# A change to a kernel

A Trainium2 kernel in Tile. Each change is traced through the code before it is run; then its result is given, and at the end why.

## The inputs

From the reference program:

~~~python
D_MODEL = 1024
BATCH = 1
SEQ = 256
DEPTH = 2
CHUNK = 64
EPS = 1e-6
CONV_CH = D_MODEL // 2
CONV_WIDTH = 31
GLA_HEADS = 4
GLA_DK = D_MODEL // 16
GLA_DV = D_MODEL // 8
GLA_GATE_RANK = 16
GLA_GATE_TAU = 16.0
FOX_HEADS = 16
FOX_HD = D_MODEL // FOX_HEADS
Q_BLOCK = 128
PEER_HEADS = 8
PEER_NKEYS = 128
PEER_N = PEER_NKEYS * PEER_NKEYS
PEER_QDIM = 256
PEER_TOPK = 16
PEER_TOKEN_BLOCK = 128
EVEN_IN = 2 * CONV_CH + 2 * GLA_HEADS * GLA_DK + 2 * GLA_HEADS * GLA_DV + GLA_GATE_RANK
ODD_IN = 3 * FOX_HEADS * FOX_HD + FOX_HEADS
DEPTH_2 = 1
N_Q_HEADS = 8
N_KV_HEADS = 2
HEAD_DIM = 64
Q_GROUP = N_Q_HEADS // N_KV_HEADS
ATT_WIDTH = N_Q_HEADS * HEAD_DIM
KV_WIDTH = N_KV_HEADS * HEAD_DIM
WINDOW = 128
ATT_BLOCK = 128
SGU_WIDTH = D_MODEL // 2
SGU_GROUPS = 8
SGU_GROUP_DIM = SGU_WIDTH // SGU_GROUPS
SGU_CHUNK = 128
N_BRANCHES = 2
IN_WIDTH = ATT_WIDTH + 2 * KV_WIDTH + 2 * SGU_WIDTH + N_BRANCHES * D_MODEL
D_FF = 256 * ((8 * D_MODEL // 3 + 255) // 256)
def setup_inputs(seed=0):
    out = dict(first_inputs(seed))
    for name, value in second_inputs(seed + 1).items():
        if name != "x":
            out[name + "_2"] = value
    return out
def setup_inputs(seed=0):
    import zlib
    import numpy as np
    out = dict(_drawn_inputs(seed))
    spreads = {}
    factors = {'ev_conv_ln_b': 4.533,
     'ev_gate_b': 2.918,
     'od_q_norm_g': 4.445,
     'od_k_norm_g': 4.658,
     'ffn_norm': 3.79,
     'q_norm_2': 8.0,
     'k_norm_2': 8.0,
     'sinks_2': 115.264,
     'sgu_norm_2': 5.371,
     'conv_b_2': 4.786,
     'b_s_2': 3.157,
     'ffn_norm_2': 2.836}
    for name, (base, spread) in spreads.items():
        noise = np.random.default_rng([zlib.crc32(name.encode()), seed]).standard_normal(out[name].shape)
        drawn = base * np.exp(spread * noise) if base else spread * noise
        out[name] = jnp.asarray(drawn.astype(out[name].dtype))
    for name, factor in factors.items():
        out[name] = (out[name] * factor).astype(out[name].dtype)
    return out
~~~

## The kernel

This version passes the check below. Parts that the changes do not touch are left out, as marked.

~~~python
from collections import deque
from contextlib import ExitStack
import numpy as np
import concourse.bass as bass
import concourse.tile as tile
from concourse import mybir
from concourse._compat import with_exitstack
F32 = mybir.dt.float32
F32R = mybir.dt.float32r
BF16 = mybir.dt.bfloat16
I32 = mybir.dt.int32
U32 = mybir.dt.uint32
AF = mybir.ActivationFunctionType
OP = mybir.AluOpType
AX = mybir.AxisListType
PSUM = bass.MemoryType.PSUM
P = 128
S = 256
D = 1024
KD = 8
EPS = 1e-6
NEG = -1e30
NFF = 22
NUP = 44
CONVW = 31
NCAND = 50
NCH = 128
# ... lines 28 to 33 stand in the diff
def _blk_t(w):
    c = w.shape[1] // P
    return w.reshape(KD, P, c, P).transpose(2, 1, 0, 3).reshape(c, P, KD * P)
def _layout_cols():
    names = [("ev_norm", 8), ("od_norm", 8), ("ffn0", 8), ("ffn1", 8), ("mix2", 8), ("ffn2", 8),
             ("convw", 4 * CONVW), ("convb", 4), ("lng", 4), ("lnb", 4), ("glag", 1),
             ("odq", 1), ("odk", 1), ("q2", 1), ("k2", 1), ("sinks", 8),
             ("cw2", 3 * NUP), ("cb2", NUP), ("fgb", 16)]
    off, at = {}, 0
    for n, w in names:
        off[n] = (at, w)
        at += w
# ... lines 46 to 53 left out
def _constants():
    i = np.arange(P)
    ident = np.eye(P, dtype=np.float32)
    ones = np.ones((P, P), np.float32)
    bd64 = (i[:, None] // 64 == i[None, :] // 64).astype(np.float32)
    upper = (i[:, None] <= i[None, :]).astype(np.float32)
    tri64 = upper * bd64 / 16.0
# ... lines 61 to 63 left out
    for half in LEVELS:
        blk = i // (2 * half)
        second = (i // half) % 2
        lm.append(((blk[:, None] == blk[None, :]) & (second[:, None] == 0) & (second[None, :] == 1)))
    lm.append(i[:, None] == i[None, :])
    lmask = np.stack(lm, 1).astype(np.float32).reshape(P, 7 * P)
# ... lines 70 to 78 left out
    return {
        "c_base": np.concatenate([ident, ones, bd64, upper, tri64, iota, causal], 1).astype(np.float32),
        "c_lmask": lmask,
# ... lines 82 to 84 left out
def _pairs():
    out = []
    for a in range(16):
        for b in range(16):
            if (a + 1) * (b + 1) <= 16:
                out.append((a, b))
    return out
assert len(_pairs()) == NCAND
def host_layout(v):
    v = {k: np.asarray(x) for k, x in v.items()}
    o = dict(_constants())
    o["xT"] = v["x"][0].reshape(S, KD, P).transpose(2, 1, 0)
# ... lines 97 to 99 left out
    parts = {
        "ev_norm": _cols(v["ev_norm_mix"][0]), "od_norm": _cols(v["od_norm_mix"][0]),
        "ffn0": _cols(v["ffn_norm"][0]), "ffn1": _cols(v["ffn_norm"][1]),
        "mix2": _cols(v["mix_norm_2"][0]), "ffn2": _cols(v["ffn_norm_2"][0]),
        "convw": v["ev_conv_w"][0].reshape(CONVW, 4, P).transpose(2, 1, 0).reshape(P, 4 * CONVW),
        "convb": _cols(v["ev_conv_b"][0]), "lng": _cols(v["ev_conv_ln_g"][0]),
        "lnb": _cols(v["ev_conv_ln_b"][0]), "glag": _cols(v["ev_gla_norm_g"][0]),
# ... lines 107 to 113 left out
    o["gw2"] = np.concatenate([v["ev_gate_w2"][0], v["ev_gate_b"]], 0)
# ... lines 115 to 118 left out
    o["glrw"] = w[:, 2560:2576].reshape(KD, P, 16).transpose(1, 0, 2).reshape(P, KD * 16)
# ... lines 120 to 126 left out
    o["fzw"] = w[:, 3072:3088].reshape(KD, P, 16).transpose(1, 0, 2).reshape(P, KD * 16)
    o["s_odd"] = np.concatenate([
        w[:, 2048:3072].reshape(KD, P, D), _blk_t(w[:, 0:1024]), _blk_t(w[:, 1024:2048]),
        _blk_t(v["od_w_out"][0])])
    for l in range(2):
        o[f"s_wq{l}"] = _blk_t(v["peer_wq"][l])
        o[f"keys{l}"] = v["peer_keys"][l].reshape(16, P, P).transpose(2, 0, 1).reshape(P, 16 * P)
        o[f"s_u{l}"] = v["peer_u"][l].reshape(P, P, KD, P).transpose(1, 3, 2, 0).reshape(NCH, P, D)
# ... lines 135 to 137 left out
    half = lambda m: m.reshape(4, P, 4, 2, P).transpose(2, 1, 3, 0, 4).reshape(4, P, D)
    ga, gb = _blk_t(w[:, 1792:2816]), _blk_t(w[:, 2816:3840])
    o["s_mix2"] = np.concatenate([
        _blk_t(w[:, 512:640]), _blk_t(w[:, 640:768]), nat(w[:, 1280:1792]), _blk_t(w[:, 0:512][:, hp]),
        _blk_t(w[:, 768:1280]), ga, gb,
        half(v["w_oa_2"][0][hp]), half(v["w_ob_2"][0]), _blk_t(v["w_out_2"][0])])
    up = _blk_t(v["w_up_2"][0])
    o["s_up"] = np.stack([up[:NFF], up[NFF:]], 1).reshape(NUP, P, D)
    o["s_down"] = (v["w_down_2"][0].reshape(NFF, P, KD, P).transpose(2, 0, 1, 3)
# ... lines 147 to 150 left out
class Background:
    def __init__(self):
        self.q = deque()
        self.credit = 0.0
    def add(self, gen):
        self.q.append(gen)
    def _one(self):
        try:
            return next(self.q[0])
        except StopIteration:
            self.q.popleft()
            return 0.0
    def run(self, ns):
        if not self.q:
            self.credit = 0.0
            return
        self.credit += ns
        while self.q and self.credit > 0:
            self.credit -= self._one()
    def drain(self):
# ... lines 171 to 176 stand in the diff
        self.raw_n, self.parts_n, self.look = raw, parts, look
        self.raws, self.split = deque(), deque()
        self.i_dma = self.i_split = self.i_use = 0
        self.n = len(aps)
    def _dma(self):
        t = self.pool.tile([P, D], F32, tag="w_raw", name="w_raw", bufs=self.raw_n)
        self.nc.sync.dma_start(t, self.aps[self.i_dma])
        self.raws.append(t)
        self.i_dma += 1
    def _split(self):
        nc = self.nc
        while self.i_dma < min(self.n, self.i_split + self.raw_n):
            self._dma()
        raw = self.raws.popleft()
        hi = self.pool.tile([P, D], F32R, tag="w_hi", name="w_hi", bufs=self.parts_n)
        lo = self.pool.tile([P, D], F32R, tag="w_lo", name="w_lo", bufs=self.parts_n)
        nc.scalar.activation(hi, raw, AF.Copy)
        nc.vector.tensor_sub(lo, raw, hi.bitcast(F32))
        self.split.append((hi, lo))
        self.i_split += 1
    def prime(self):
        while self.i_split < min(self.n, self.i_use + self.look):
            self._split()
    def get(self):
        self.i_use += 1
        while self.i_split < min(self.n, self.i_use + self.look):
# ... lines 203 to 205 left out
def body(ctx: ExitStack, tc: tile.TileContext, a, out, phases=(0, 6)):
    nc = tc.nc
    ctx.enter_context(tc.manual_schedule())
    base = ctx.enter_context(tc.tile_pool(name="base", bufs=1))
    ring = ctx.enter_context(tc.tile_pool(name="ring", bufs=1))
    psum = ctx.enter_context(tc.tile_pool(name="psum", bufs=1, space=PSUM))
    def pj(name="pj"):
        return psum.tile([P, 512], F32, tag="pj", name=name, bufs=2)
    def pa(name="pa"):
        return psum.tile([P, 512], F32, tag="pa", name=name, bufs=2)
    def acc(i, name="acc"):
        return psum.tile([P, 512], F32, tag=f"acc{i}", name=f"{name}{i}")
    xT = base.tile([P, KD, S], F32, name="xT")
    cols = base.tile([P, NCOLS], F32, name="cols")
    cb = base.tile([P, 7 * P], F32, name="cb")
    epst = base.tile([P, 1], F32, name="epst")
    nc.sync.dma_start(xT, a["xT"])
    nc.gpsimd.dma_start(cb, a["c_base"])
    nc.gpsimd.dma_start(cols, a["colp"])
    scr = base.tile([P, 1], F32, name="scr")
    nc.vector.memset(epst, EPS)
    ident, ones, bd64, upper, tri64, iota, causal = [cb[:, i * P:(i + 1) * P] for i in range(7)]
    def col(name, i=0, n=1):
        at, w = COLS[name]
        assert i + n <= w
        return cols[:, at + i:at + i + n]
    aps = []
    for name, n in STREAM:
        for i in range(n):
# ... lines 235 to 241 stand in the diff
        mm(o, l[0], r[0], start, False)
        mm(o, l[0], r[1], False, False)
        mm(o, l[1], r[0], False, stop)
    def split_to(hi, lo, src):
        nc.scalar.activation(hi, src, AF.Copy)
        nc.vector.tensor_sub(lo, src, hi.bitcast(F32))
    def new_h(pool):
        return (pool.tile([P, KD, S], F32R, name="h_hi", tag="h_hi"),
                pool.tile([P, KD, S], F32R, name="h_lo", tag="h_lo"))
    def preload(func):
        nc.scalar.activation(scr, epst, func)
    def bcast_rows(o, src):
        nc.tensor.transpose(o, src.to_broadcast([P, P]), ident)
    def norm_h(pool, gain, room=None):
        h = new_h(pool)
        if room is None:
            room = pool.tile([P, 4, S], F32, name="n_room")
        ps = pa("n_ps")
        for k in range(KD):
            sq = room[:, k % 2]
            nc.scalar.activation(sq, xT[:, k], AF.Square)
            for tb in range(2):
                mm(ps[:, tb:tb + 1], sq[:, tb * P:(tb + 1) * P], ones[:, 0:1], k == 0 and tb == 0, k == KD - 1)
        rs = base.tile([P, 2], F32, name="n_rs", tag="n_rs")
        nc.scalar.activation(rs, ps[:, 0:2], AF.Sqrt, bias=epst, scale=1.0 / D)
        nc.vector.reciprocal(rs, rs)
        rb = pa("n_rb")
        for tb in range(2):
            bcast_rows(rb[:, tb * P:(tb + 1) * P], rs[:, tb:tb + 1])
        for k in range(KD):
            t = room[:, 2 + k % 2]
# ... lines 273 to 284 stand in the diff
            mm3(o, wk, [t[:, k] for t in h], k == 0, k == KD - 1)
    def residual(n, ps):
        nc.vector.tensor_add(xT[:, n], xT[:, n], ps)
    def even():
# ... lines 289 to 359 stand in the diff
                    k = 2 * j + kk
# ... lines 361 to 485 stand in the diff
            tp = es.enter_context(tc.tile_pool(name=f"pe_t{l}", bufs=2))
            X = sp.tile([P, NCH, S], F32, name="X")
            NT = 12
            tail = X.rearrange("p c t -> p (c t)")
            cur = [NCH * S]
            def carve(n):
                cur[0] -= n
                return tail[:, cur[0]:cur[0] + n]
            qT = carve(16 * S).rearrange("p (b t) -> p b t", b=16)
            keys = carve(16 * P)
            sc = carve(32 * P).rearrange("p (b t n) -> p b t n", b=16, t=2)
            sc2 = [carve(P) for _ in range(2)]
# ... lines 498 to 514 left out
            h = norm_h(sp, f"ffn{l}", room=X[:, 0:4])
            routed = sp.tile([P, 4, S], F32, name="routed")
            e1T, ne1T, e2T, gT = [routed[:, i] for i in range(4)]
            def topk(b, tb):
                e, hd = b % 2, b // 2
                s, s2 = sc[:, b, tb], sc2[tb]
                vv, ii = v16[:, tb, e, hd], iu[:, tb, e, hd]
# ... lines 522 to 524 left out
                yield 600
                nc.vector.max_index(ii[:, 0:8], vv[:, 0:8], s)
                nc.vector.max_index(ii[:, 8:16], vv[:, 8:16], s2)
                yield 400
            def route():
                nc.vector.tensor_copy(i16.rearrange("p t e h r -> p (t e h r)"),
                                      iu.rearrange("p t e h r -> p (t e h r)"))
                nc.vector.tensor_scalar(i16[:, :, 0].rearrange("p t h r -> p t (h r)"),
                                        i16[:, :, 0].rearrange("p t h r -> p t (h r)"), 128.0, None, op0=OP.mult)
                yield 600
                for src, dst in ((v16, cand), (i16, pay)):
                    for tb in range(2):
                        d = dst[:, tb * 8:(tb + 1) * 8]
                        at = 0
                        for r in range(5):
                            nb = 16 // (r + 1)
                            nc.vector.tensor_add(d[:, :, at:at + nb], src[:, tb, 1, :, 0:nb],
                                                 src[:, tb, 0, :, r:r + 1].to_broadcast([P, 8, nb]))
                            at += nb
                        for r in range(5, 8):
                            nc.vector.tensor_add(d[:, :, at:at + 2], src[:, tb, 1, :, 0:2],
                                                 src[:, tb, 0, :, r:r + 1].to_broadcast([P, 8, 2]))
                            at += 2
                        nc.vector.tensor_add(d[:, :, at:at + 8], src[:, tb, 0, :, 8:16],
                                             src[:, tb, 1, :, 0:1].to_broadcast([P, 8, 8]))
                        assert at + 8 == NCAND
                        yield 1200
                for g in range(16):
# ... lines 553 to 558 left out
                    yield 650
                nc.vector.tensor_copy(pf, pu)
                for g in range(16):
                    eq = eqt[g % 2]
                    nc.vector.tensor_tensor(eq, iota[:, 0:NCAND].unsqueeze(1).to_broadcast([P, 16, NCAND]),
                                            pf[:, g].unsqueeze(2).to_broadcast([P, 16, NCAND]), op=OP.is_equal)
                    nc.vector.tensor_tensor(eq, eq, pay[:, g].unsqueeze(1).to_broadcast([P, 16, NCAND]), op=OP.mult)
                    nc.vector.tensor_reduce(ef[:, g], eq, axis=AX.X, op=OP.add)
                    yield 2700
                nc.vector.tensor_copy(gsum, gv[:, :, 0])
                nc.vector.tensor_sub(gv, gv, gsum.unsqueeze(2).to_broadcast([P, 16, 16]))
                nc.scalar.activation(gv, gv, AF.Exp)
                nc.vector.tensor_reduce(gsum, gv, axis=AX.X, op=OP.add)
                nc.vector.reciprocal(gsum, gsum)
                nc.vector.tensor_mul(gv, gv, gsum.unsqueeze(2).to_broadcast([P, 16, 16]))
                yield 1200
                ef2 = ef.rearrange("p g r -> p (g r)")
                nc.vector.tensor_copy(ei, ef2)
                nc.vector.tensor_single_scalar(ei, ei, 7, op=OP.arith_shift_right)
                nc.vector.tensor_copy(e1, ei)
                nc.vector.scalar_tensor_tensor(e2, e1, -128.0, ef2, op0=OP.mult, op1=OP.add)
                yield 900
                gv2 = gv.rearrange("p g r -> p (g r)")
                for src, dst in ((e1, e1T), (e2, e2T), (gv2, gT)):
                    ps = pa("rt")
                    for tb in range(2):
                        nc.tensor.transpose(ps[:, tb * P:(tb + 1) * P], src[:, tb * P:(tb + 1) * P], ident)
# ... lines 586 to 662 left out
            bg.drain()
# ... lines 664 to 684 left out
    def odd():
        with ExitStack() as es:
            sp = es.enter_context(tc.tile_pool(name="od", bufs=1))
            tp = es.enter_context(tc.tile_pool(name="od_t", bufs=2))
# ... lines 689 to 703 left out
            zab = sp.tile([P, 2, 16], F32, name="fzab")
# ... lines 705 to 708 left out
            f2 = lambda t: t.rearrange("p a b -> p (a b)")
            nc.vector.scalar_tensor_tensor(f2(lf), f2(z), 0.0, f2(zab), op0=OP.min, op1=OP.subtract)
            va = [acc(i, "va") for i in range(4)]
            vn = sp.tile([P, 2, D], F32, name="vn")
# ... lines 713 to 733 left out
            sq = sp.tile([P, 16, S], F32, name="qk_sq")
# ... lines 735 to 739 left out
            for b in range(0, 16, 2):
                ps = pa("qn_ps")
                mm(ps, bd64, sq[:, b:b + 2].rearrange("p a b -> p (a b)"), True, True)
                nc.scalar.activation(sq[:, b:b + 2].rearrange("p a b -> p (a b)"), ps, AF.Sqrt,
                                     bias=epst, scale=1.0 / 64)
# ... lines 745 to 750 left out
            for b in range(8):
                po = acc(2 + b % 2, "po")
                for e in range(2):
                    hd = 2 * b + e
                    pr = slice(e * 64, (e + 1) * 64)
# ... lines 756 to 790 left out
    def mix2():
        with ExitStack() as es:
            sp = es.enter_context(tc.tile_pool(name="m2", bufs=1))
            tp = es.enter_context(tc.tile_pool(name="m2_t", bufs=2))
# ... lines 795 to 805 left out
            f2 = lambda t: t.rearrange("p a b -> p (a b)")
            qk = sp.tile([P, 5, S], F32, name="qk")
            sq = sp.tile([P, 5, S], F32, name="qk_sq")
# ... lines 809 to 813 left out
            vn = sp.tile([P, 2, P], F32, name="vn")
# ... lines 815 to 822 left out
            for j in range(4):
                w = st.get()
                for kk in range(2):
                    k = 2 * j + kk
                    for tb in range(2):
                        hk = [t[:, k, tb * P:(tb + 1) * P] for t in h]
                        mm3(va[tb], hk, [t[:, kk * 512:(kk + 1) * 512] for t in w], k == 0, k == KD - 1)
            for b in range(4):
                ps = pj("q_ps")
                proj_t(h, ps[:, :S])
                nc.vector.tensor_copy(qk[:, b], ps[:, :S])
                nc.scalar.activation(sq[:, b], qk[:, b], AF.Square)
# ... lines 835 to 837 left out
            for b in range(4):
                ps = pj("su_ps")
                proj_t(h, ps[:, :S])
                nc.scalar.activation(su[:, b], ps[:, :S], AF.Gelu_apprx_tanh)
            ssq = sp.tile([P, 2], F32, name="ssq")
            for tb in range(2):
                t = tp.tile([P, 512], F32, name="svsq", tag="t512")
                nc.scalar.activation(t, sv[:, tb], AF.Square, accum_out=ssq[:, tb:tb + 1])
            nc.scalar.activation(ssq, ssq, AF.Sqrt, bias=epst, scale=1.0 / 512)
            for b0, n in ((0, 2), (2, 2), (4, 1)):
                ps = pa("qn_ps")
                mm(ps[:, :n * S], bd64, f2(sq[:, b0:b0 + n]), True, True)
                nc.scalar.activation(f2(sq[:, b0:b0 + n]), ps[:, :n * S], AF.Sqrt, bias=epst, scale=1.0 / 64)
            nc.vector.reciprocal(sq, sq)
            for b in range(5):
                nc.vector.scalar_tensor_tensor(qk[:, b], qk[:, b], col("q2" if b < 4 else "k2"), sq[:, b],
                                               op0=OP.mult, op1=OP.mult)
            nc.vector.tensor_scalar(qk[:, 0:4], qk[:, 0:4], 0.125, None, op0=OP.mult)
            nc.vector.reciprocal(ssq, ssq)
            for tb in range(2):
                nc.vector.scalar_tensor_tensor(sv[:, tb], sv[:, tb], ssq[:, tb:tb + 1], sgug,
                                               op0=OP.mult, op1=OP.mult)
# ... lines 860 to 862 left out
            for p in range(4):
                ps = pa("mx_ps")
                for e in range(2):
                    g = 2 * p + e
                    o = ps[e * 64:(e + 1) * 64]
                    for tb in range(2):
                        mm(o[:, tb * P:(tb + 1) * P], sv[:, tb, g * 64:(g + 1) * 64], wsT[:, g], tb == 0, False)
                        mm(o[:, tb * P:(tb + 1) * P], ones[0:1, 0:64], bs[:, g], False, True)
                nc.vector.tensor_mul(ys[:, p], ps[:, :S], su[:, p])
                split_to(yg[0][:, p], yg[1][:, p], ys[:, p])
            def attend(b):
                po = acc(2 + b % 2, "po")
                for e in range(2):
                    hd = b + 4 * e
                    pr = slice(e * 64, (e + 1) * 64)
                    lg = acc(e, "lg")
                    lt = [lg[:, 0:P], lg[:, P:P + S]]
                    for tb in range(2):
                        n = (tb + 1) * P
                        mm(lt[tb], qk[pr, b, tb * P:(tb + 1) * P], qk[pr, 4, 0:n], tb == 0, False)
                        mm(lt[tb], ident, alibi[:, hd, S - n:S], False, True)
                    mx = tp.tile([P, 6], F32, name="mx", tag="mx", bufs=4)
                    pb = tp.tile([P, 3, P], F32, name="pb", tag="pb", bufs=3)
                    for tb in range(2):
                        pbt = pb[:, 0] if tb == 0 else pb[:, 1:3].rearrange("p a b -> p (a b)")
                        nc.vector.tensor_reduce(mx[:, tb:tb + 1], lt[tb], axis=AX.X, op=OP.max)
                        nc.vector.tensor_scalar(mx[:, tb:tb + 1], mx[:, tb:tb + 1], col("sinks", hd), -1.0,
                                                op0=OP.max, op1=OP.mult)
                        nc.scalar.activation(pbt, lt[tb], AF.Exp, bias=mx[:, tb:tb + 1],
                                             accum_out=mx[:, 2 + tb:3 + tb])
                        nc.scalar.activation(mx[:, 4 + tb:5 + tb], mx[:, tb:tb + 1], AF.Exp, bias=col("sinks", hd))
                    nc.vector.tensor_add(mx[:, 2:4], mx[:, 2:4], mx[:, 4:6])
                    nc.vector.reciprocal(mx[:, 2:4], mx[:, 2:4])
                    for tb in range(2):
                        pbt = pb[:, 0] if tb == 0 else pb[:, 1:3].rearrange("p a b -> p (a b)")
                        nc.vector.tensor_scalar(pbt, pbt, mx[:, 2 + tb:3 + tb], None, op0=OP.mult)
                    pt = pa("pt")
                    for j in range(3):
                        nc.tensor.transpose(pt[:, j * P:(j + 1) * P], pb[:, j], ident)
                    pts = tp.tile([P, 3, P], F32, name="pts", tag="pts", bufs=3)
                    nc.vector.tensor_copy(pts.rearrange("p a b -> p (a b)"), pt[:, :3 * P])
                    hv = slice(e * 64, (e + 1) * 64)
                    mm(po[pr, 0:P], vn[:, 0, hv], pts[:, 0], True, True)
                    mm(po[pr, P:S], vn[:, 0, hv], pts[:, 1], False, False)
                    mm(po[pr, P:S], vn[:, 1, hv], pts[:, 2], False, True)
                split_to(ya[0][:, b], ya[1][:, b], po[:, :S])
            gt = sp.tile([P, 16, S], F32, name="gt")
            for b in range(16):
                ps = pj("g_ps")
                proj_t(h, ps[:, :S])
                nc.vector.tensor_copy(gt[:, b], ps[:, :S])
                if b % 4 == 3:
                    attend(b // 4)
            for i in range(4):
                nc.scalar.activation(f2(gt[:, 4 * i:4 * i + 4]), f2(gt[:, 4 * i:4 * i + 4]), AF.Sigmoid)
            for nm, y in (("a", ya), ("b", yg)):
                for j in range(4):
                    w = st.get()
# ... lines 921 to 927 stand in the diff
                            nc.vector.tensor_mul(gt[:, 8 + n], gt[:, 8 + n], ps[:, :S])
                            nc.vector.tensor_add(gt[:, n], gt[:, n], gt[:, 8 + n])
                            split_to(h[0][:, n], h[1][:, n], gt[:, n])
            for n in range(KD):
                ps = pj("wo")
                proj_t(h, ps[:, :S])
                residual(n, ps[:, :S])
    def mlp():
        with ExitStack() as es:
            sp = es.enter_context(tc.tile_pool(name="ml", bufs=1))
            tp = es.enter_context(tc.tile_pool(name="ml_t", bufs=2))
            h = norm_h(sp, "ffn2")
            m = (sp.tile([P, NFF, S], F32R, name="m_hi"), sp.tile([P, NFF, S], F32R, name="m_lo"))
            def conv(ps, b):
                z = tp.tile([P, S], F32, name="z", tag="z", bufs=4)
                w = lambda j: col("cw2", 3 * b + j)
                nc.scalar.activation(z, ps[:, :S], AF.Identity, scale=w(2), bias=col("cb2", b))
                for j in (1, 0):
                    s = 2 - j
                    nc.vector.scalar_tensor_tensor(z[:, s:], ps[:, :S - s], w(j), z[:, s:], op0=OP.mult, op1=OP.add)
                return z
            for i in range(NFF):
                zz = []
                for e in range(2):
                    ps = pj("up")
                    proj_t(h, ps[:, :S])
                    zz.append(conv(ps, i + e * NFF))
                sg = tp.tile([P, S], F32, name="sg", tag="sg")
                nc.scalar.activation(sg, zz[0], AF.Silu)
                nc.vector.tensor_mul(sg, sg, zz[1])
                split_to(m[0][:, i], m[1][:, i], sg)
            w = None
            for n in range(KD):
                ps = pj("dn")
                for i in range(NFF):
# ... lines 963 to 965 left out
                    mm3(ps[:, :S], [t[:, (f % 8) * P:(f % 8 + 1) * P] for t in w], [t[:, i] for t in m],
                        i == 0, i == NFF - 1)
                residual(n, ps[:, :S])
# ... lines 969 to 975 left out
def kernel(**inputs):
# ... lines 977 to 981 left out
    out = nc.dram_tensor("out_xT", (P, KD, S), F32, kind="ExternalOutput").ap()
# ... lines 983 to 987 left out
~~~

## The check

Each version is built for the chip and then run in the instruction-level simulator with its race detector on. The run must end, and the outputs must be finite and agree with the reference within bounds. A version can fail by a data race, a semaphore race, a deadlock, NaN or inf, wrong values, a read of memory that it has not written, or a refusal by the build. The simulator fills memory that was never written with NaN and refuses most reads of bytes that still belong to an earlier tile. Tile gives a tile its slot at its first write; tiles of one tag take their slots in the order in which the code first writes them, while other ready work may be reordered; a deadlock over slots is found when the kernel is built.

## Change 1, to the kernel above

~~~diff
--- before.py
+++ after.py
@@ -28,6 +28,8 @@
 LEVELS = (32, 16, 8, 4, 2, 1)
 ACT_HOT = 3
 G_COST = 1500
+E_SLACK = 1500
+CONV_PE = 8
 U_SLACK = 1500
 def _cols(v):
     return np.asarray(v).reshape(-1, P).T
@@ -171,6 +173,16 @@
         while self.q:
             self._one()
         self.credit = 0.0
+class Flow:
+    def __init__(self):
+        self.active = []
+    def add(self, gen):
+        self.active.append(gen)
+    def step(self):
+        self.active = [g for g in self.active if next(g, self) is not self]
+    def drain(self):
+        while self.active:
+            self.step()
 class Stream:
     def __init__(self, nc, pool, aps, raw, parts, look):
         self.nc, self.pool, self.aps = nc, pool, aps
@@ -235,7 +247,7 @@
             aps.append(a[name][i])
     st = Stream(nc, ring, aps, raw=3, parts=3, look=2)
     bg = Background()
-    hw = {}
+    flow = Flow()
     def mm(o, l, r, start, stop):
         nc.tensor.matmul(o, l, r, start=start, stop=stop, skip_group_check=True)
     def mm3(o, l, r, start, stop):
@@ -273,12 +285,19 @@
             nc.vector.scalar_tensor_tensor(t, xT[:, k], col(gain, k), rb[:, :S], op0=OP.mult, op1=OP.mult)
             split_to(h[0][:, k], h[1][:, k], t)
         return h
-    def proj_t(h, o, nk=KD, start=True, stop=True, w=None, w_off=0):
+    def proj_t(h, o, ks=tuple(range(KD)), w=None, w_off=0):
         if w is None:
             w = st.get()
-        for k in range(nk):
+        for k in ks:
             wk = [t[:, w_off + k * P:w_off + (k + 1) * P] for t in w]
-            mm3(o, wk, [t[:, k] for t in h], start and k == 0, stop and k == nk - 1)
+            mm3(o, wk, [t[:, k] for t in h], k == ks[0], k == ks[-1])
+    def out_proj(y, ks=tuple(range(KD))):
+        for n in range(KD):
+            ps = pj("wo")
+            proj_t(y, ps[:, :S], ks)
+            residual(n, ps[:, :S])
+            if n == KD - 3:
+                preload(AF.Sqrt)
     def proj_small(h, w, o, m):
         for k in range(KD):
             wk = [t[:, k * m:(k + 1) * m] for t in w]
@@ -289,71 +308,131 @@
         with ExitStack() as es:
             sp = es.enter_context(tc.tile_pool(name="ev", bufs=1))
             tp = es.enter_context(tc.tile_pool(name="ev_t", bufs=2))
-            h = norm_h(sp, "ev_norm")
             gw = sp.tile([P, KD * 16], F32, name="glrw")
             gw2 = sp.tile([17, S], F32, name="gw2")
             lmask = sp.tile([P, 7, P], F32, name="lmask")
             nc.gpsimd.dma_start(gw, a["glrw"])
             nc.gpsimd.dma_start(gw2, a["gw2"])
             nc.gpsimd.dma_start(lmask, a["c_lmask"].rearrange("p (l t) -> p l t", l=7))
-            gws = (sp.tile([P, KD * 16], F32R, name="gws_h"), sp.tile([P, KD * 16], F32R, name="gws_l"))
-            split_to(gws[0], gws[1], gw)
+            h = norm_h(sp, "ev_norm")
+            f2 = lambda t: t.rearrange("p a b -> p (a b)")
             y = (sp.tile([P, KD, S], F32R, name="y_hi"), sp.tile([P, KD, S], F32R, name="y_lo"))
-            glr = sp.tile([17, S], F32, name="glr")
-            nc.vector.memset(glr, 1.0)
-            ps = pa("glr_ps")
-            proj_small(h, gws, ps[:16, :S], 16)
-            nc.scalar.activation(glr[:16], ps[:16, :S], AF.Copy)
-            la = sp.tile([P, 2, S], F32, name="la")
-            ps = pa("z_ps")
-            for tb in range(2):
-                mm(ps[:, tb * S:(tb + 1) * S], glr[:, tb * P:(tb + 1) * P], gw2, tb == 0, tb == 1)
-            zab = tp.tile([P, 512], F32, name="zab", tag="t512")
-            nc.scalar.activation(zab, ps, AF.Abs)
-            nc.scalar.activation(zab, zab, AF.Exp, scale=-1.0)
-            nc.scalar.activation(zab, zab, AF.Ln, bias=1.0)
-            nc.vector.scalar_tensor_tensor(la.rearrange("p a b -> p (a b)"), ps, 0.0, zab,
-                                           op0=OP.min, op1=OP.subtract)
-            bT = sp.tile([P, 2, S], F32, name="bT")
-            ps = pa("b_ps")
-            for p in range(2):
-                for tb in range(2):
-                    mm(ps[:, p * S + tb * P:p * S + (tb + 1) * P], la[:, tb, p * P:(p + 1) * P], tri64,
-                       p + tb == 0, p + tb == 2)
-            nc.vector.tensor_copy(bT.rearrange("p a b -> p (a b)"), ps)
             ub = sp.tile([P, 4, 30 + S], F32, name="ub")
             yc = sp.tile([P, 4, S], F32, name="yc")
             nc.vector.memset(ub[:, :, 0:30], 0.0)
+            kT = sp.tile([P, 2, S], F32, name="kT")
+            qT = sp.tile([P, 2, S], F32, name="qT")
+            bT = sp.tile([P, 2, S], F32, name="bT")
+            vn = sp.tile([P, 2, 512], F32, name="vn")
+            sr = sp.tile([P, 4, S], F32, name="sr")
+            eb = sp.tile([P, 2, S], F32, name="eb")
+            qe = sp.tile([P, 2, S], F32, name="qe")
+            kd = sp.tile([P, 2, S], F32, name="kd")
+            kdn = sp.tile([P, 2, S], F32, name="kdn")
+            stt = sp.tile([P, 2, 3, P], F32, name="state")
+            zs = [sp.tile([P, 2, S], F32, name=f"z{half}") for half in LEVELS]
+            def decays():
+                gws = (sp.tile([P, KD * 16], F32R, name="gws_h"), sp.tile([P, KD * 16], F32R, name="gws_l"))
+                split_to(gws[0], gws[1], gw)
+                yield
+                glr = sp.tile([17, S], F32, name="glr")
+                nc.vector.memset(glr, 1.0)
+                ps = pa("glr_ps")
+                proj_small(h, gws, ps[:16, :S], 16)
+                yield
+                nc.scalar.activation(glr[:16], ps[:16, :S], AF.Copy)
+                yield
+                la = sp.tile([P, 2, S], F32, name="la")
+                ps = pa("z_ps")
+                for tb in range(2):
+                    mm(ps[:, tb * S:(tb + 1) * S], glr[:, tb * P:(tb + 1) * P], gw2, tb == 0, tb == 1)
+                yield
+                zab = tp.tile([P, 512], F32, name="zab", tag="t512")
+                nc.scalar.activation(zab, ps, AF.Abs)
+                nc.scalar.activation(zab, zab, AF.Exp, scale=-1.0)
+                nc.scalar.activation(zab, zab, AF.Ln, bias=1.0)
+                nc.vector.scalar_tensor_tensor(f2(la), ps, 0.0, zab, op0=OP.min, op1=OP.subtract)
+                yield
+                ps = pa("b_ps")
+                for p in range(2):
+                    for tb in range(2):
+                        mm(ps[:, p * S + tb * P:p * S + (tb + 1) * P], la[:, tb, p * P:(p + 1) * P], tri64,
+                           p + tb == 0, p + tb == 2)
+                yield
+                nc.vector.tensor_copy(f2(bT), ps)
+                yield
             def conv(c):
-                nc.vector.tensor_scalar(yc[:, c], ub[:, c, 0:S], col("convw", c * CONVW), col("convb", c),
-                                        op0=OP.mult, op1=OP.add)
-                yield 250
-                for j in range(1, CONVW):
+                for j in range(CONV_PE, CONVW):
                     nc.vector.scalar_tensor_tensor(yc[:, c], ub[:, c, j:j + S], col("convw", c * CONVW + j),
                                                    yc[:, c], op0=OP.mult, op1=OP.add)
-                    yield 340
+                    yield 400
+            def conv_pe(c, pe):
+                for j in range(CONV_PE):
+                    dg = tp.tile([P, P], F32, name="dg", tag="dg", bufs=4)
+                    nc.scalar.activation(dg, ident, AF.Copy, scale=col("convw", c * CONVW + j))
+                    mm(pe, dg, ub[:, c, j:j + S], j == 0 and c % 2 == 0, j == CONV_PE - 1)
+                    if j % 2:
+                        yield
+                nc.vector.tensor_scalar(yc[:, c], pe, col("convb", c), None, op0=OP.add)
+                bg.add(conv(c))
+            flow.add(decays())
+            pe = [acc(2, "pe"), acc(3, "pe")]
             for c in range(4):
                 pv = pj("aval")
                 proj_t(h, pv[:, :S])
+                flow.step()
+                bg.run(E_SLACK)
                 pg = pj("agate")
                 proj_t(h, pg[:, :S])
                 sg = tp.tile([P, S], F32, name="sg", tag="t256")
                 nc.scalar.activation(sg, pg[:, :S], AF.Sigmoid)
                 nc.vector.tensor_mul(ub[:, c, 30:], pv[:, :S], sg)
-                bg.add(conv(c))
-                bg.run(2400)
-            kq = []
-            for n in range(2):
-                t = sp.tile([P, 2, S], F32, name=f"kq{n}")
+                flow.add(conv_pe(c, pe[c // 2][:, (c % 2) * S:(c % 2 + 1) * S]))
+                flow.step()
+                bg.run(E_SLACK)
+            for t, scale in ((kT, 1.0), (qT, 0.125)):
                 for p in range(2):
                     ps = pj("kq")
                     proj_t(h, ps[:, :S])
-                    nc.scalar.activation(t[:, p], ps[:, :S], AF.Copy, scale=(1.0, 0.125)[n])
-                    bg.run(1200)
-                kq.append(t)
-            kT, qT = kq
+                    nc.scalar.activation(t[:, p], ps[:, :S], AF.Copy, scale=scale)
+                    flow.step()
+                    bg.run(E_SLACK)
+            flow.drain()
+            def levels():
+                nc.scalar.activation(f2(eb), f2(bT), AF.Exp)
+                b4 = f2(bT).rearrange("p (c t) -> p c t", t=64)
+                nc.vector.tensor_sub(f2(kd).rearrange("p (c t) -> p c t", t=64),
+                                     b4[:, :, 63:64].to_broadcast([P, 8, 64]), b4)
+                nc.scalar.activation(f2(kd), f2(kd), AF.Exp)
+                nc.vector.tensor_mul(f2(qe), f2(qT), f2(eb))
+                nc.vector.tensor_mul(f2(kd), f2(kd), f2(kT))
+                yield
+                ps = pa("kd_ps")
+                for tb in range(2):
+                    for p in range(2):
+                        nc.tensor.transpose(ps[:, tb * S + p * P:tb * S + (p + 1) * P],
+                                            kd[:, p, tb * P:(tb + 1) * P], ident)
+                nc.scalar.activation(f2(kdn), ps, AF.Copy)
+                v4 = lambda t, half: f2(t).rearrange("p (b s t) -> p b s t", s=2, t=half)
+                for half, z in zip(LEVELS, zs):
+                    nb = 512 // (2 * half)
+                    bb = f2(bT).rearrange("p (b t) -> p b t", t=2 * half)
+                    nc.vector.tensor_sub(f2(z).rearrange("p (b t) -> p b t", t=2 * half), bb,
+                                         bb[:, :, half - 1:half].to_broadcast([P, nb, 2 * half]))
+                    zz = v4(z, half)
+                    nc.scalar.activation(zz[:, :, 0], zz[:, :, 0], AF.Exp, scale=-1.0)
+                    nc.scalar.activation(zz[:, :, 1], zz[:, :, 1], AF.Exp)
+                    if half in (16, 4):
+                        yield
+                yield
+                for half, z in zip(LEVELS, zs):
+                    zz = v4(z, half)
+                    nc.vector.tensor_mul(zz[:, :, 0], zz[:, :, 0], v4(kT, half)[:, :, 0])
+                    nc.vector.tensor_mul(zz[:, :, 1], zz[:, :, 1], v4(qT, half)[:, :, 1])
+                    if half in (16, 4):
+                        yield
+            flow.add(levels())
             va = [acc(0, "va"), acc(1, "va")]
-            vn = sp.tile([P, 2, 512], F32, name="vn")
             for j in range(4):
                 w = st.get()
                 for kk in range(2):
@@ -361,125 +440,114 @@
                     for tb in range(2):
                         hk = [t[:, k, tb * P:(tb + 1) * P] for t in h]
                         mm3(va[tb], hk, [t[:, kk * 512:(kk + 1) * 512] for t in w], k == 0, k == KD - 1)
-                bg.run(1200)
+                flow.step()
+                bg.run(E_SLACK)
             for tb in range(2):
                 nc.scalar.activation(vn[:, tb], va[tb], AF.Copy)
-            f2 = lambda t: t.rearrange("p a b -> p (a b)")
-            eb = sp.tile([P, 2, S], F32, name="eb")
-            qe = sp.tile([P, 2, S], F32, name="qe")
-            kd = sp.tile([P, 2, S], F32, name="kd")
-            nc.scalar.activation(f2(eb), f2(bT), AF.Exp)
-            nc.vector.tensor_mul(f2(qe), f2(qT), f2(eb))
-            b4 = f2(bT).rearrange("p (c t) -> p c t", t=64)
-            nc.vector.tensor_sub(f2(kd).rearrange("p (c t) -> p c t", t=64),
-                                 b4[:, :, 63:64].to_broadcast([P, 8, 64]), b4)
-            nc.scalar.activation(f2(kd), f2(kd), AF.Exp)
-            nc.vector.tensor_mul(f2(kd), f2(kd), f2(kT))
-            zs = []
-            for half in LEVELS:
-                z = sp.tile([P, 2, S], F32, name=f"z{half}")
-                v4 = lambda t: f2(t).rearrange("p (b s t) -> p b s t", s=2, t=half)
-                nb = 512 // (2 * half)
-                bb = f2(bT).rearrange("p (b t) -> p b t", t=2 * half)
-                nc.vector.tensor_sub(f2(z).rearrange("p (b t) -> p b t", t=2 * half), bb,
-                                     bb[:, :, half - 1:half].to_broadcast([P, nb, 2 * half]))
-                nc.scalar.activation(v4(z)[:, :, 0], v4(z)[:, :, 0], AF.Exp, scale=-1.0)
-                nc.scalar.activation(v4(z)[:, :, 1], v4(z)[:, :, 1], AF.Exp)
-                nc.vector.tensor_mul(v4(z)[:, :, 0], v4(z)[:, :, 0], v4(kT)[:, :, 0])
-                nc.vector.tensor_mul(v4(z)[:, :, 1], v4(z)[:, :, 1], v4(qT)[:, :, 1])
-                zs.append((z, z))
-            zs.append((kT, qT))
-            kdn = sp.tile([P, 2, S], F32, name="kdn")
-            ps = pa("kd_ps")
-            for tb in range(2):
-                for p in range(2):
-                    nc.tensor.transpose(ps[:, tb * S + p * P:tb * S + (p + 1) * P],
-                                        kd[:, p, tb * P:(tb + 1) * P], ident)
-            nc.vector.tensor_copy(f2(kdn), ps)
-            sr = sp.tile([P, 4, S], F32, name="sr")
-            def rproj(c):
+            flow.drain()
+            def states():
+                for c in range(3):
+                    tb, r = divmod(c, 2)
+                    ps = pa("s_ps")
+                    for p in range(2):
+                        for e in range(2):
+                            hd = 2 * p + e
+                            mm(ps[e * 64:(e + 1) * 64, p * P:(p + 1) * P],
+                               kdn[r * 64:(r + 1) * 64, tb, hd * 64:(hd + 1) * 64],
+                               vn[r * 64:(r + 1) * 64, tb, hd * P:(hd + 1) * P], p == 0, True)
+                    for p in range(2):
+                        if c == 0:
+                            nc.vector.tensor_copy(stt[:, p, 0], ps[:, p * P:(p + 1) * P])
+                        else:
+                            nc.vector.scalar_tensor_tensor(stt[:, p, c], stt[:, p, c - 1],
+                                                           eb[:, p, c * 64 + 63:c * 64 + 64],
+                                                           ps[:, p * P:(p + 1) * P], op0=OP.mult, op1=OP.add)
+                    yield
+            zl = [(z, z) for z in zs] + [(kT, qT)]
+            oT = [acc(0, "oT"), acc(1, "oT")]
+            started = set()
+            def inner(hd, tb):
+                p, e = divmod(hd, 2)
+                pr = slice(e * 64, (e + 1) * 64)
+                ts = slice(tb * P, (tb + 1) * P)
+                pm = [pj("pm"), pa("pm")] if tb else [acc(2, "pm"), acc(3, "pm")]
+                for l, (za, zb) in enumerate(zl):
+                    mm(pm[l // 4][:, (l % 4) * P:(l % 4 + 1) * P], za[pr, p, ts], zb[pr, p, ts],
+                       l % 4 == 0, True)
+                yield
+                sm = tp.tile([P, 7, P], F32, name="sm", tag="sm", bufs=3)
+                nc.vector.tensor_mul(f2(sm[:, :4]), pm[0], f2(lmask[:, :4]))
+                nc.vector.tensor_mul(f2(sm[:, 4:]), pm[1][:, :3 * P], f2(lmask[:, 4:]))
+                yield
+                for l in range(7):
+                    mm(oT[p][:, e * S + tb * P:e * S + (tb + 1) * P], vn[:, tb, hd * P:(hd + 1) * P], sm[:, l],
+                       p not in started, l == 6)
+                    started.add(p)
+                for c in (2 * tb, 2 * tb + 1):
+                    if c > 0:
+                        mm(oT[p][:, e * S + c * 64:e * S + (c + 1) * 64], stt[pr, p, c - 1],
+                           qe[pr, p, c * 64:(c + 1) * 64], False, True)
+                yield
+            flow.add(states())
+            for hd in range(4):
                 ps = pj("r")
                 proj_t(h, ps[:, :S])
-                nc.scalar.activation(sr[:, c], ps[:, :S], AF.Silu)
-            states = {}
-            stt = sp.tile([P, 2, 3, P], F32, name="state")
-            for c in range(3):
-                tb, r = divmod(c, 2)
-                ps = pa("s_ps")
-                for p in range(2):
-                    for e in range(2):
-                        hd = 2 * p + e
-                        mm(ps[e * 64:(e + 1) * 64, p * P:(p + 1) * P],
-                           kdn[r * 64:(r + 1) * 64, tb, hd * 64:(hd + 1) * 64],
-                           vn[r * 64:(r + 1) * 64, tb, hd * P:(hd + 1) * P], p == 0, True)
-                for p in range(2):
-                    if c == 0:
-                        nc.vector.tensor_copy(stt[:, p, 0], ps[:, p * P:(p + 1) * P])
-                    else:
-                        nc.vector.scalar_tensor_tensor(stt[:, p, c], stt[:, p, c - 1],
-                                                       eb[:, p, c * 64 + 63:c * 64 + 64],
-                                                       ps[:, p * P:(p + 1) * P], op0=OP.mult, op1=OP.add)
-            oT = [acc(0, "oT"), acc(1, "oT")]
-            for p in range(2):
-                for e in range(2):
-                    hd = 2 * p + e
-                    pr = slice(e * 64, (e + 1) * 64)
-                    rproj(hd)
-                    for tb in range(2):
-                        ts = slice(tb * P, (tb + 1) * P)
-                        o = oT[p][:, e * S + tb * P:e * S + (tb + 1) * P]
-                        pm = [acc(2, "pm"), acc(3, "pm")]
-                        for l, (zl, zr) in enumerate(zs):
-                            mm(pm[l // 4][:, (l % 4) * P:(l % 4 + 1) * P], zl[pr, p, ts], zr[pr, p, ts],
-                               l % 4 == 0, True)
-                        sm = tp.tile([P, 7, P], F32, name="sm", tag="sm")
-                        nc.vector.tensor_mul(sm[:, :4].rearrange("p l t -> p (l t)"), pm[0],
-                                             lmask[:, :4].rearrange("p l t -> p (l t)"))
-                        nc.vector.tensor_mul(sm[:, 4:].rearrange("p l t -> p (l t)"), pm[1][:, :3 * P],
-                                             lmask[:, 4:].rearrange("p l t -> p (l t)"))
-                        bg.run(600)
-                        for l in range(7):
-                            mm(o, vn[:, tb, hd * P:(hd + 1) * P], sm[:, l], e == 0 and tb == 0 and l == 0, l == 6)
-                        for c in (2 * tb, 2 * tb + 1):
-                            if c > 0:
-                                mm(oT[p][:, e * S + c * 64:e * S + (c + 1) * 64], stt[pr, p, c - 1],
-                                   qe[pr, p, c * 64:(c + 1) * 64], False, True)
-            bg.drain()
+                nc.scalar.activation(sr[:, hd], ps[:, :S], AF.Silu)
+                flow.step()
+                bg.run(E_SLACK / 2)
+                for tb in range(2):
+                    flow.add(inner(hd, tb))
+                    flow.step()
+                    bg.run(E_SLACK / 2)
+            preload(AF.Sqrt)
+            flow.drain()
+            ps = pa("o_ps")
             for p in range(2):
                 sq = tp.tile([P, 512], F32, name="osq", tag="t512")
                 nc.scalar.activation(sq, oT[p], AF.Square)
-                ps = pa("o_ps")
-                mm(ps, ones, sq, True, True)
-                rs = tp.tile([P, 512], F32, name="ors", tag="t512")
-                nc.scalar.activation(rs, ps, AF.Sqrt, bias=epst, scale=1.0 / P)
-                nc.vector.reciprocal(rs, rs)
+                for i in range(4):
+                    mm(ps[:, 4 * p + i:4 * p + i + 1], sq[:, i * P:(i + 1) * P], ones[:, 0:1], p + i == 0, True)
+            rs = tp.tile([P, 8], F32, name="ors", tag="ors")
+            nc.scalar.activation(rs, ps[:, 0:8], AF.Sqrt, bias=epst, scale=1.0 / P)
+            nc.vector.reciprocal(rs, rs)
+            bg.run(3000)
+            for p in range(2):
+                rb = acc(2 + p, "rb")
+                for i in range(4):
+                    bcast_rows(rb[:, i * P:(i + 1) * P], rs[:, 4 * p + i:4 * p + i + 1])
+                g = f2(sr[:, 2 * p:2 * p + 2])
+                nc.vector.tensor_mul(g, g, rb)
                 t = tp.tile([P, 512], F32, name="oy", tag="t512")
-                nc.vector.scalar_tensor_tensor(t, oT[p], col("glag"), rs, op0=OP.mult, op1=OP.mult)
-                nc.vector.tensor_mul(t, t, sr[:, 2 * p:2 * p + 2].rearrange("p a b -> p (a b)"))
-                split_to(y[0][:, 4 + 2 * p:6 + 2 * p].rearrange("p a b -> p (a b)"),
-                         y[1][:, 4 + 2 * p:6 + 2 * p].rearrange("p a b -> p (a b)"), t)
+                nc.vector.scalar_tensor_tensor(t, oT[p], col("glag"), g, op0=OP.mult, op1=OP.mult)
+                split_to(f2(y[0][:, 4 + 2 * p:6 + 2 * p]), f2(y[1][:, 4 + 2 * p:6 + 2 * p]), t)
+            bg.drain()
+            st2 = tp.tile([P, 4], F32, name="cst", tag="cst")
             ps = pa("mu_ps")
             for c in range(4):
-                mm(ps[:, :S], ones, yc[:, c], c == 0, c == 3)
-            mu = tp.tile([P, S], F32, name="mu", tag="t256")
-            nc.scalar.activation(mu, ps[:, :S], AF.Copy, scale=1.0 / 512)
+                for tb in range(2):
+                    mm(ps[:, tb:tb + 1], yc[:, c, tb * P:(tb + 1) * P], ones[:, 0:1], c + tb == 0, c == 3)
+            nc.vector.tensor_scalar(st2[:, 0:2], ps[:, 0:2], 1.0 / 512, None, op0=OP.mult)
+            mb = pa("mu_b")
+            for tb in range(2):
+                bcast_rows(mb[:, tb * P:(tb + 1) * P], st2[:, tb:tb + 1])
             sq = sp.tile([P, 4, S], F32, name="csq")
             ps = pa("var_ps")
             for c in range(4):
-                nc.vector.tensor_sub(yc[:, c], yc[:, c], mu)
+                nc.vector.tensor_sub(yc[:, c], yc[:, c], mb[:, :S])
                 nc.scalar.activation(sq[:, c], yc[:, c], AF.Square)
-                mm(ps[:, :S], ones, sq[:, c], c == 0, c == 3)
-            rs = tp.tile([P, S], F32, name="crs", tag="t256")
-            nc.scalar.activation(rs, ps[:, :S], AF.Sqrt, bias=epst, scale=1.0 / 512)
-            nc.vector.reciprocal(rs, rs)
+                for tb in range(2):
+                    mm(ps[:, tb:tb + 1], sq[:, c, tb * P:(tb + 1) * P], ones[:, 0:1], c + tb == 0, c == 3)
+            nc.scalar.activation(st2[:, 2:4], ps[:, 0:2], AF.Sqrt, bias=epst, scale=1.0 / 512)
+            preload(AF.Silu)
+            nc.vector.reciprocal(st2[:, 2:4], st2[:, 2:4])
+            rb = pa("rs_b")
+            for tb in range(2):
+                bcast_rows(rb[:, tb * P:(tb + 1) * P], st2[:, 2 + tb:3 + tb])
             for c in range(4):
-                nc.vector.tensor_mul(yc[:, c], yc[:, c], rs)
+                nc.vector.tensor_mul(yc[:, c], yc[:, c], rb[:, :S])
                 nc.scalar.activation(sq[:, c], yc[:, c], AF.Silu, scale=col("lng", c), bias=col("lnb", c))
                 split_to(y[0][:, c], y[1][:, c], sq[:, c])
-            for n in range(KD):
-                ps = pj("wo")
-                proj_t(y, ps[:, :S])
-                residual(n, ps[:, :S])
+            out_proj(y, (4, 5, 6, 7, 0, 1, 2, 3))
     def peer(l):
         with ExitStack() as es:
             sp = es.enter_context(tc.tile_pool(name=f"pe{l}", bufs=1))
@@ -921,7 +989,7 @@
                     for r in range(2):
                         n = 2 * j + r
                         ps = pj("o_ps")
-                        proj_t(y, ps[:, :S], nk=4, w=w, w_off=r * 512)
+                        proj_t(y, ps[:, :S], (0, 1, 2, 3), w=w, w_off=r * 512)
                         if nm == "a":
                             nc.vector.tensor_mul(gt[:, n], gt[:, n], ps[:, :S])
                         else:
~~~

### Trace

1. The hunks, in order.
 - Constants `E_SLACK` and `CONV_PE = 8` are added, and a class `Flow` that advances generators in code order.
 - `hw = {}` becomes `flow = Flow()`.
 - `proj_t` takes `ks` in place of `nk/start/stop`; `out_proj` is new.
 - `even()`: the DMAs move ahead of `norm_h`. The gate chain becomes `decays` (tag pa). Taps 0..7 become diagonal matmuls in `conv_pe` (acc2, acc3, new tag dg). `levels`, `states` and `inner` become generators; `pm` for tb=1 uses pj and pa; sm has bufs=3.
 - The norms use [P,1] sums and `bcast_rows`. The output projection runs k in the order 4..7, 0..3.
 - `mix2`: one call is rewritten to `(0, 1, 2, 3)`.

2. `Flow.step`: `next(g, self) is not self`. A bare `yield` gives None, which keeps the generator; exhaustion returns self, which drops it. No generator calls `flow.add`, so the list is not changed under the comprehension. `drain` ends because every generator is finite.

3. `proj_t`: is a start flag lost with the reordered ks? For (4,5,6,7,0,1,2,3) start is at k=4 and stop at k=3. The weight slice and `t[:, k]` use the same k, so the sum only changes order. In mix2, ks (0..3) with `w_off=r*512` gives the old slices. Callers in omitted lines that might pass `nk=`, or use `hw`, are not visible. Every printed caller fits.

4. Stream order: the c loop takes 8 blocks, kT 2, qT 2, va 4, r 4, wo 8. The old code took them in that order, k before q included. Each block is used before the next get.

5. `decays`: seven yields, one per flow step, and the c loop makes eight steps. All pa tiles in that stretch belong to decays: glr_ps is read before z_ps is written, and z_ps is read by zab and la before b_ps. In glr, the memset of 17 rows precedes the write of rows 0..15, so row 16 remains 1. `bT` is written at trip 7, before `levels` is added. gw and gw2 come by DMA issued earlier, and Tile orders the reads.

6. `conv_pe`, flags. c=0 and c=1 share bank acc2 in halves 0:256 and 256:512. Could c=1 clear the partial sum of c=0? Start is `j == 0 and c % 2 == 0`. c=0 runs j=0,1 in the second step of trip 0; c=1 first runs in the second step of trip 1, without start. It therefore finds clear bits, overwrites, and then accumulates. This is the Trainium skill's PSUM idiom of one first_mm with disjoint columns. c=2 opens acc3 with start, and c=3 follows it. DVE reads pe for c=0 in the same stretch where PE writes the half of c=1; Tile's bank tracking orders that pair.

7. `conv_pe`, values. `dg` is ident scaled per partition by tap j, and dg.T @ ub[:, c, j:j+S] is tap j. ub columns 30.. are written before `flow.add`, and columns 0..29 by the memset. After j=7 comes yc = pe + convb, and then `conv` with j from 8 to 30. Taps 0..7 and 8..30 cover all 31 once. yc is written before bg can touch it, since `bg.add` follows. `flow.drain()` finishes all four before `levels`. Each dg is used directly after its write, so four slots cannot lock.

8. Is `activation(dg, ident, AF.Copy, scale=col(...))` legal? The ScalarE page gives scale as an immediate or a [128,1] pointer operand; the tables page mentions a special Copy operand handling without detail. Nothing printed forbids it, so a small doubt stays.

9. `levels`: the first step writes eb, kd and qe from bT, kT and qT, all finished by the drain. kd_ps is written and copied within one step. Each z gets its exponentials (-1 on half 0, +1 on half 1) before the second loop multiplies by kT and qT. v4 takes half as an argument, so no late binding occurs. kdn, vn and the zs are complete after the second `flow.drain()`.

10. `states` against `inner`, by hand. Trip hd=0: the step gives states c=0. Add inner(0,0), step: states c=1, then (0,0) stage 1 in acc2/acc3. Add inner(0,1), step: states c=2, (0,0) stage 2, (0,1) stage 1 in pj/pa. hd=1: r takes a pj, silu reads it, and the step runs (0,0) stage 3 and (0,1) stage 2. Stage 3 of (0,0) needs stt 0; that of (0,1) needs stt 1 and 2, one step later. All are written before.

11. Slots. pj: r0, pm(0,1), r1. r1 takes r0's slot, whose read by silu came earlier in code. r2 takes the slot of pm(0,1), which was read in the step after r1. pa: s_ps tiles are read in their own step; pm tiles are read one step later. acc2/acc3 of inner(1,0) follow the stage 2 of (0,0). sm holds at most one or two live tiles of three. The last inner(3,1) ends in the drain, before o_ps. No cycle over slots appears.

12. oT flags: `p not in started` is true only for the first matmul into bank p, with all 128 output partitions. Other column blocks find clear bits. State products come after the seven masked ones of the same block, without start. va in acc0/acc1 was read into vn before the first oT write.
 Row tiles: the state products of e=0 and e=1 use different row halves into one bank. Between them stand seven K=128 products on that bank, from the stage 3 of the next head; these wait for that head's `sm`, which DVE makes from `pm` products issued behind the state products of e=0. In `states`, r alternates, but each c has its own pa tile and a read before reuse.

13. The GLA norm: column 4p+i is the sum over dv for 128 tokens, i = 2e+tb, which matches the oT layout e*S+tb*P. One start at p+i==0 clears the bank and the other seven columns overwrite. rb[:, i*P..] broadcasts the same column. g = sr*rb and then oT*glag*g: each DVE instruction has one PSUM tensor. rb in acc2/acc3 follows the drained pm tiles.

14. Conv layernorm: `bg.drain()` comes before the mean. mu_ps start at c+tb==0 clears once; tb=1 overwrites and then both add. pa tiles: mu_ps, mb, var_ps, rs_b. var_ps takes the bank of mu_ps after its read; mb is read through the loop; rs_b comes after the last of those reads. The transposes into mb and rb lie in other banks than the running sums. st2 columns 0:2 and 2:4 are each written before they are read.

15. Space: dg adds 2 KiB, sm 3.5 KiB, the rest is tiny; even() stands near 165 KiB per partition, well below the limit. `preload` writes only scr.

16. Weighing: no ordering, flag or slot fault was found. The riskiest new access is the shared conv bank acc2/acc3, closed by `j == 0 and c % 2 == 0` together with the step order. What remains open is the pointer scale on Copy and the omitted callers of `proj_t`. The forecast is that the version should pass.

Verdict before the run: it passes the check (chance of passing: 87 in 100).

### Result

The version passed the check.

## Why change 1 passed

A near version deadlocked:

~~~text
DeadlockException: Deadlock detected!
Tile pm3_925 (needed by I-930, InstMatmult from kernel.py::252) is waiting for a slot of tag 'acc3' of pool 'psum' (bufs=1); all of that tag's slots are held by pe3_183.
Tile w_raw_1035 (needed by I-1036, InstDMACopy from kernel.py::195) is waiting for a slot of tag 'w_raw' (without tag= or offset=, a tile's tag is its name) of pool 'ring' (bufs=3); all of that tag's slots are held by w_raw_832, w_raw_877, w_raw_956.
If the tiles on a line above must be live at the same time, raise bufs= for their tag or give some of them another tag.
  line 1052, in kernel: with tile.TileContext(nc) as tc:
~~~

From that version to this one:

~~~diff
--- before.py
+++ after.py
@@ -362,7 +362,5 @@
                 nc.vector.tensor_copy(f2(bT), ps)
                 yield
-            def conv(c, pe):
-                nc.vector.tensor_scalar(yc[:, c], pe, col("convb", c), None, op0=OP.add)
-                yield 400
+            def conv(c):
                 for j in range(CONV_PE, CONVW):
                     nc.vector.scalar_tensor_tensor(yc[:, c], ub[:, c, j:j + S], col("convw", c * CONVW + j),
@@ -376,5 +374,6 @@
                     if j % 2:
                         yield
-                bg.add(conv(c, pe))
+                nc.vector.tensor_scalar(yc[:, c], pe, col("convb", c), None, op0=OP.add)
+                bg.add(conv(c))
             flow.add(decays())
             pe = [acc(2, "pe"), acc(3, "pe")]
~~~

The fragile place is the hand-over of banks `acc2` and `acc3` (one slot each) from `pe` to `pm` in `inner`. The code decides it: on its engine, the last read of a tile must not be issued behind work that depends on the write that needs its slot. Here `nc.vector.tensor_scalar(yc[:, c], pe, col("convb", c), None, op0=OP.add)` stands in `conv_pe` before `bg.add(conv(c))`, and the flow steps of the `c` loop and of the kT/qT loop issue all four reads, the last in the fourth kT/qT step, before `levels` is added. The background conv then touches only SBUF.

In the near version that read was the first piece of `conv(c, pe)` in the background queue. Each channel costs 24 pieces of 400 ns. `conv(0)` is queued in the second step of trip c=2; eleven runs of 1500 and one of 750 give 17250 ns before the first `pm` write, hence 44 pieces: all 24 of channel 0 and 20 of channel 1. Channels 0 and 1 had released `acc2`, while the reads for channels 2 and 3 were still to be issued. So `pm3_925` waits for `acc3`, held by `pe3_183`, exactly as the message says, and no `acc2` line appears. The `w_raw_1035` line is likely a consequence: later weight blocks wait behind the blocked matmul.

On a chip. No chip run of this version is shown, and a pass in the simulator leaves that open.

The trace in hindsight. The forecast was right. Step 7 decided it: the read of `pe` comes before `bg.add`, and all four channels are finished before `levels`. Its "`flow.drain()` finishes all four" is inexact: each `conv_pe` ends in its fifth step, channel 3 in the fourth kT/qT step, so that drain finds nothing left. It argued from `yc`, though; the release of `acc3` to the first `pm` was never stated, and step 11 began only with `inner(1,0)`.

Step 11 leaves out pm(1,1) in "r2 takes the slot of pm(0,1)": the pj order is r0, pm(0,1), r1, pm(1,1), r2, so likely pm(1,1) follows pm(0,1) and r2 follows r1. Step 5 is false in "written at trip 7": it is the seventh flow step, in trip c=3.

The pass settles, for build and simulator, the pointer scale on `AF.Copy` and the omitted callers of `proj_t`. Step 3 left those callers open.

To carry over. When work moves into a budgeted background queue, count how many pieces are issued before the next tile of the same one-slot PSUM tag is first written, and check that the last read of the old tile is among them.
